# Interleaving the second block's value-row gathers with the third block's key-row dots, with the vector engine's side work re-timed

A Trainium2 kernel in raw Bass, reviewed for correctness before it was run.

## The reference

~~~python
import math
import jax, jax.numpy as jnp
from jax import lax
import numpy as np
D_MODEL = 1024
BATCH = 1
SEQ = 512
DEPTH = 1
DEC_BATCH = 8
DEC_SEQ = 1
PAST_LEN = 4096
PAGE_SIZE = 128
MLA_HEADS = 8
MLA_NOPE = 64
MLA_ROPE = 32
MLA_V = 64
KV_RANK = 128
ROPE_THETA = 10000.0
FOX_HEADS = 8
FOX_DIM = 64
D_MIX = MLA_HEADS * MLA_V + FOX_HEADS * FOX_DIM
Q_BLOCK = 128
SPLITS = (MLA_HEADS * MLA_NOPE, MLA_HEADS * MLA_ROPE, KV_RANK, MLA_ROPE,
          FOX_HEADS * FOX_DIM, FOX_HEADS * FOX_DIM, FOX_HEADS * FOX_DIM, FOX_HEADS)
D_IN_PROJ = MLA_HEADS * (MLA_NOPE + MLA_ROPE) + KV_RANK + MLA_ROPE + 3 * FOX_HEADS * FOX_DIM + FOX_HEADS
PEER_HEADS = 8
PEER_KEYS = 128
PEER_EXPERTS = PEER_KEYS * PEER_KEYS
PEER_DKEY = 256
PEER_TOPK = 16
PEER_BLOCK = 128
NORM_EPS = 1e-6
NEG_INF = -1e30
kernel_name = 'hybrid_mla_fox_peer_step'
def rmsnorm(x, g):
    x32 = x.astype(jnp.float32)
    y = x32 * lax.rsqrt(jnp.mean(x32 * x32, axis=-1, keepdims=True) + NORM_EPS)
    return (y * g.astype(jnp.float32)).astype(x.dtype)
def rope(x, pos):
    half = MLA_ROPE // 2
    inv = jnp.power(ROPE_THETA, -jnp.arange(half, dtype=jnp.float32) / half)
    ang = pos.astype(jnp.float32)[:, None] * inv
    if x.ndim == 4:
        ang = ang[:, None, :]
    cos, sin = jnp.cos(ang), jnp.sin(ang)
    x32 = x.astype(jnp.float32)
    x1, x2 = x32[..., :half], x32[..., half:]
    return jnp.concatenate([x1 * cos - x2 * sin, x1 * sin + x2 * cos], axis=-1).astype(x.dtype)
def causal_block_attention(q_parts, k_parts, v, q_pos, k_pos, scale, c_q=None, c_k=None):
    B, T, H, _ = q_parts[0].shape
    qb = min(Q_BLOCK, T)
    nb = T // qb
    def blocks(a):
        return jnp.swapaxes(a.reshape((B, nb, qb) + a.shape[2:]), 0, 1)
    xs = (tuple(blocks(q) for q in q_parts), q_pos.reshape(nb, qb))
    if c_q is not None:
        xs = xs + (blocks(c_q),)
        ck = jnp.transpose(c_k, (0, 2, 1))[:, :, None, :]
    def one_block(args):
        qs, pos = args[0], args[1]
        s = None
        for qi, ki in zip(qs, k_parts):
            spec = 'bqhd,bsd->bhqs' if ki.ndim == 3 else 'bqhd,bshd->bhqs'
            term = jnp.einsum(spec, qi, ki, preferred_element_type=jnp.float32)
            s = term if s is None else s + term
        s = s * scale
        if c_q is not None:
            s = s + jnp.transpose(args[2].astype(jnp.float32), (0, 2, 1))[..., None] - ck
        mask = k_pos[None, :] <= pos[:, None]
        s = jnp.where(mask[None, None], s, NEG_INF)
        p = jax.nn.softmax(s, axis=-1)
        return jnp.einsum('bhqs,bshd->bqhd', p.astype(v.dtype), v)
    out = lax.map(one_block, xs)
    return jnp.swapaxes(out, 0, 1).reshape(B, T, H, v.shape[-1])
def token_mixers(xn, past, w_in, b_forget, g_q_nope, g_q_pe, g_ckv, g_k_pe, w_ukv, g_k_nope,
                 g_fox_q, g_fox_k, g_out_mla, g_out_fox, w_o):
    B, T, _ = xn.shape
    n_past = 0 if past is None else past[0].shape[1]
    pos = n_past + jnp.arange(T, dtype=jnp.int32)
    proj = jnp.einsum('btd,de->bte', xn, w_in)
    split_points = np.cumsum(SPLITS)[:-1].tolist()
    q_nope, q_pe, ckv, kpe, fq, fk, fv, f_logit = jnp.split(proj, split_points, axis=-1)
    q_nope = rmsnorm(q_nope.reshape(B, T, MLA_HEADS, MLA_NOPE), g_q_nope)
    q_pe = rope(rmsnorm(q_pe.reshape(B, T, MLA_HEADS, MLA_ROPE), g_q_pe), pos)
    ckv = rmsnorm(ckv, g_ckv)
    kpe = rope(rmsnorm(kpe, g_k_pe), pos)
    fq = rmsnorm(fq.reshape(B, T, FOX_HEADS, FOX_DIM), g_fox_q)
    fk = rmsnorm(fk.reshape(B, T, FOX_HEADS, FOX_DIM), g_fox_k)
    fv = fv.reshape(B, T, FOX_HEADS, FOX_DIM)
    logf = jax.nn.log_sigmoid((f_logit + b_forget).astype(jnp.float32))
    if past is None:
        ckv_all, kpe_all, fk_all, fv_all, logf_all = ckv, kpe, fk, fv, logf
    else:
        p_ckv, p_kpe, p_fk, p_fv, p_logf = past
        ckv_all = jnp.concatenate([p_ckv, ckv], axis=1)
        kpe_all = jnp.concatenate([p_kpe, kpe], axis=1)
        fk_all = jnp.concatenate([p_fk, fk], axis=1)
        fv_all = jnp.concatenate([p_fv, fv], axis=1)
        logf_all = jnp.concatenate([p_logf.astype(jnp.float32), logf], axis=1)
    S = n_past + T
    k_pos = jnp.arange(S, dtype=jnp.int32)
    kv = jnp.einsum('bsr,re->bse', ckv_all, w_ukv).reshape(B, S, MLA_HEADS, MLA_NOPE + MLA_V)
    k_nope = rmsnorm(kv[..., :MLA_NOPE], g_k_nope)
    v_mla = kv[..., MLA_NOPE:]
    o_mla = causal_block_attention((q_nope, q_pe), (k_nope, kpe_all), v_mla, pos, k_pos,
                                   (MLA_NOPE + MLA_ROPE) ** -0.5)
    c = jnp.cumsum(logf_all.astype(jnp.float32), axis=1)
    o_fox = causal_block_attention((fq,), (fk_all,), fv_all, pos, k_pos, FOX_DIM ** -0.5,
                                   c_q=c[:, n_past:], c_k=c)
    mixed = jnp.concatenate([rmsnorm(o_mla.reshape(B, T, MLA_HEADS * MLA_V), g_out_mla),
                             rmsnorm(o_fox.reshape(B, T, FOX_HEADS * FOX_DIM), g_out_fox)], axis=-1)
    out = jnp.einsum('bte,ed->btd', mixed, w_o)
    return out, (ckv, kpe, fk, fv, logf)
def peer_ffn(xn, w_peer_q, peer_sub_keys, peer_u, peer_v):
    B, T, D = xn.shape
    N = B * T
    n_blocks = -(-N // PEER_BLOCK)
    pad = n_blocks * PEER_BLOCK - N
    xf = jnp.pad(xn.reshape(N, D), ((0, pad), (0, 0))).reshape(n_blocks, PEER_BLOCK, D)
    def one_block(xb):
        q = jnp.einsum('td,de->te', xb, w_peer_q).reshape(PEER_BLOCK, PEER_HEADS, 2, PEER_DKEY // 2)
        s = jnp.einsum('thpc,hpkc->thpk', q, peer_sub_keys, preferred_element_type=jnp.float32)
        top_s, top_i = lax.top_k(s, PEER_TOPK)
        cand_s = (top_s[:, :, 0, :, None] + top_s[:, :, 1, None, :]).reshape(PEER_BLOCK, PEER_HEADS, PEER_TOPK * PEER_TOPK)
        cand_i = (top_i[:, :, 0, :, None] * PEER_KEYS + top_i[:, :, 1, None, :]).reshape(PEER_BLOCK, PEER_HEADS, PEER_TOPK * PEER_TOPK)
        best_s, best_pos = lax.top_k(cand_s, PEER_TOPK)
        expert = jnp.take_along_axis(cand_i, best_pos, axis=-1)
        gate = jax.nn.softmax(best_s, axis=-1)
        u = peer_u[expert]
        act = jax.nn.gelu(jnp.einsum('thkd,td->thk', u, xb, preferred_element_type=jnp.float32), approximate=False)
        return jnp.einsum('thk,thkd->td', (gate * act).astype(peer_v.dtype), peer_v[expert])
    y = lax.map(one_block, xf).reshape(n_blocks * PEER_BLOCK, D)[:N]
    return y.reshape(B, T, D).astype(xn.dtype)
def decoder_layer(x, past, g_attn, w_in, b_forget, g_q_nope, g_q_pe, g_ckv, g_k_pe, w_ukv, g_k_nope,
                  g_fox_q, g_fox_k, g_out_mla, g_out_fox, w_o, g_ffn, w_peer_q, peer_sub_keys, peer_u, peer_v):
    mix, rows = token_mixers(rmsnorm(x, g_attn), past, w_in, b_forget, g_q_nope, g_q_pe, g_ckv, g_k_pe,
                             w_ukv, g_k_nope, g_fox_q, g_fox_k, g_out_mla, g_out_fox, w_o)
    h = x + mix
    y = h + peer_ffn(rmsnorm(h, g_ffn), w_peer_q, peer_sub_keys, peer_u, peer_v)
    return y, rows
def setup_inputs(seed: int = 0) -> dict:
    key = jax.random.key(seed)
    k = jax.random.split(key, 32)
    f32 = jnp.float32
    def nrm(i, shape, scale):
        return scale * jax.random.normal(k[i], shape, f32)
    def gain(i, shape):
        return 1.0 + 0.1 * jax.random.normal(k[i], shape, f32)
    n_pages = PAST_LEN // PAGE_SIZE
    n_used = DEC_BATCH * n_pages
    n_pool = n_used + n_used // 4
    page_table = jax.random.permutation(k[7], n_pool)[:n_used].reshape(DEC_BATCH, n_pages).astype(jnp.int32)
    pool = (DEPTH, n_pool, PAGE_SIZE)
    return {
        'x_prompt': nrm(0, (BATCH, SEQ, D_MODEL), 1.0),
        'x_sample': nrm(1, (DEC_BATCH, DEC_SEQ, D_MODEL), 1.0),
        'cache_mla_latent': nrm(2, pool + (KV_RANK,), 1.0),
        'cache_mla_kpe': nrm(3, pool + (MLA_ROPE,), 1.0),
        'cache_fox_k': nrm(4, pool + (FOX_HEADS, FOX_DIM), 1.0),
        'cache_fox_v': nrm(5, pool + (FOX_HEADS, FOX_DIM), 1.0),
        'cache_fox_logf': jax.nn.log_sigmoid(3.0 + jax.random.normal(k[6], pool + (FOX_HEADS,), f32)),
        'page_table': page_table,
        'g_attn': gain(8, (DEPTH, D_MODEL)),
        'w_in': nrm(9, (DEPTH, D_MODEL, D_IN_PROJ), D_MODEL ** -0.5),
        'b_forget': jnp.linspace(1.0, 6.0, FOX_HEADS, dtype=f32)[None, :] + nrm(10, (DEPTH, FOX_HEADS), 0.1),
        'g_q_nope': gain(11, (DEPTH, MLA_NOPE)),
        'g_q_pe': gain(12, (DEPTH, MLA_ROPE)),
        'g_ckv': gain(13, (DEPTH, KV_RANK)),
        'g_k_pe': gain(14, (DEPTH, MLA_ROPE)),
        'w_ukv': nrm(15, (DEPTH, KV_RANK, MLA_HEADS * (MLA_NOPE + MLA_V)), KV_RANK ** -0.5),
        'g_k_nope': gain(16, (DEPTH, MLA_NOPE)),
        'g_fox_q': gain(17, (DEPTH, FOX_DIM)),
        'g_fox_k': gain(18, (DEPTH, FOX_DIM)),
        'g_out_mla': gain(19, (DEPTH, MLA_HEADS * MLA_V)),
        'g_out_fox': gain(20, (DEPTH, FOX_HEADS * FOX_DIM)),
        'w_o': nrm(21, (DEPTH, D_MIX, D_MODEL), D_MIX ** -0.5),
        'g_ffn': gain(22, (DEPTH, D_MODEL)),
        'w_peer_q': nrm(23, (DEPTH, D_MODEL, PEER_HEADS * PEER_DKEY), D_MODEL ** -0.5),
        'peer_sub_keys': nrm(24, (DEPTH, PEER_HEADS, 2, PEER_KEYS, PEER_DKEY // 2), (PEER_DKEY // 2) ** -0.5),
        'peer_u': nrm(25, (DEPTH, PEER_EXPERTS, D_MODEL), D_MODEL ** -0.5),
        'peer_v': nrm(26, (DEPTH, PEER_EXPERTS, D_MODEL), PEER_HEADS ** -0.5),
    }
def reference(x_prompt, x_sample, cache_mla_latent, cache_mla_kpe, cache_fox_k, cache_fox_v, cache_fox_logf,
              page_table, g_attn, w_in, b_forget, g_q_nope, g_q_pe, g_ckv, g_k_pe, w_ukv, g_k_nope,
              g_fox_q, g_fox_k, g_out_mla, g_out_fox, w_o, g_ffn, w_peer_q, peer_sub_keys, peer_u, peer_v):
    def gather(cache):
        g = cache[page_table]
        return g.reshape((g.shape[0], g.shape[1] * g.shape[2]) + g.shape[3:])
    y_prompt, y_sample = x_prompt, x_sample
    prompt_rows, sample_rows = [], []
    for l in range(DEPTH):
        lw = (g_attn[l], w_in[l], b_forget[l], g_q_nope[l], g_q_pe[l], g_ckv[l], g_k_pe[l], w_ukv[l],
              g_k_nope[l], g_fox_q[l], g_fox_k[l], g_out_mla[l], g_out_fox[l], w_o[l], g_ffn[l],
              w_peer_q[l], peer_sub_keys[l], peer_u[l], peer_v[l])
        y_prompt, rows_p = decoder_layer(y_prompt, None, *lw)
        past = (gather(cache_mla_latent[l]), gather(cache_mla_kpe[l]), gather(cache_fox_k[l]),
                gather(cache_fox_v[l]), gather(cache_fox_logf[l]))
        y_sample, rows_s = decoder_layer(y_sample, past, *lw)
        prompt_rows.append(rows_p)
        sample_rows.append(rows_s)
    lat_p, kpe_p, fk_p, fv_p, lf_p = [jnp.stack([r[i] for r in prompt_rows]) for i in range(5)]
    lat_s, kpe_s, fk_s, fv_s, lf_s = [jnp.stack([r[i] for r in sample_rows]) for i in range(5)]
    return (y_prompt, y_sample, lat_p, kpe_p, fk_p, fv_p, lf_p, lat_s, kpe_s, fk_s, fv_s, lf_s)
_drawn_inputs = setup_inputs
def setup_inputs(seed=0):
    import zlib
    import numpy as np
    out = dict(_drawn_inputs(seed))
    spreads = {}
    factors = {}
    for name, (base, spread) in spreads.items():
        noise = np.random.default_rng([zlib.crc32(name.encode()), seed]).standard_normal(out[name].shape)
        drawn = base * np.exp(spread * noise) if base else spread * noise
        out[name] = __import__('jax').numpy.asarray(drawn.astype(out[name].dtype))
    for name, factor in factors.items():
        out[name] = (out[name] * factor).astype(out[name].dtype)
    return out
~~~

## The kernel before

This version passed the check below.

Parts that the change does not touch are left out, as marked.

~~~python
from contextlib import ExitStack
import numpy as np
import concourse.bass as bass
from concourse import mybir
ALU = mybir.AluOpType
ACT = mybir.ActivationFunctionType
AX = mybir.AxisListType
F32 = mybir.dt.float32
U32 = mybir.dt.uint32
I32 = mybir.dt.int32
P = 128
D = 1024
DC = D // P
T = 512
NB = T // P
BD = 8
PAST = 4096
PAGE = 128
NPG = PAST // PAGE
H = 8
NOPE = 64
RP = 32
VD = 64
R = 128
FD = 64
KM = NOPE + RP
KF = FD + 2
QW = H * (KM + KF)
WIN = 2472
PHEADS = 8
NHP = 2 * PHEADS
TOPK = 16
SLOTS = PHEADS * TOPK
EPS = 1e-6
S_MLA = float(KM) ** -0.5
S_FOX = float(FD) ** -0.5
NEG = -1e30
RING = 8
KU = 4
NU = 2 * NPG
NCH = 8
CW = PAST // NCH
K_U1, K_V1, K_U2, K_V2 = range(0, 17), range(17, 32), range(32, 60), range(60, 64)
S_U, S_V = 106, 119
LEAD = [72, 128, 128]
V_V2, V_U3 = range(0, 17), range(17, NPG)
HPG = [4, 2, 1, 1]
NG = [16 // m for m in HPG]
GB = [sum(NG[:b]) for b in range(NB)]
NGROUPS = sum(NG)
TAIL_QPE, TAIL_CKV, TAIL_KPE, TAIL_F = 0, 256, 384, 416
TAIL = 424
G_QN, G_QPE, G_CKV, G_KPE, G_KN, G_FQ, G_FK, G_BF = 0, 64, 96, 224, 256, 320, 384, 448
GS = 456
C_ID, C_MASK, C_TRI, C_ONES, C_COS, C_SIN, C_DIM, C_IOTA, C_END = 0, 128, 256, 384, 512, 592, 672, 706, 722
E_HM, E_BT, E_B, E_VE, E_PAR, E_MOD, E_END = 0, 256, 384, 392, 1416, 1418, 1420
def build(nc, x_prompt, x_sample, w_in, w_k, w_v, w_kT, w_o, w_q, sub_keys, gains, g_cols, g_ffn, consts, dec_consts,
          pages, page_rows, kt_pool, kpe_pool, vn_pool, logf_pool, peer_u, peer_v,
          y_prompt, y_sample, lat_p, kpe_p, fk_p, fv_p, lf_p, lat_s, kpe_s, fk_s, fv_s, lf_s):
    ctx = ExitStack()
    with ctx:
        def sb(name, shape, dt=F32):
            return ctx.enter_context(nc.sbuf_tensor(name, shape, dt))
        def sem(name):
            return ctx.enter_context(nc.semaphore(name))
        h_dram = nc.dram_tensor("h_scratch", (NB * P + BD, D), F32, kind="Internal").ap()
        qs_dram = nc.dram_tensor("q_scratch", (BD, QW), F32, kind="Internal").ap()
        ks_dram = nc.dram_tensor("k_scratch", (BD, QW), F32, kind="Internal").ap()
        vs_dram = nc.dram_tensor("v_scratch", (BD, H * FD), F32, kind="Internal").ap()
        cs_dram = nc.dram_tensor("c_scratch", (BD, R), F32, kind="Internal").ap()
        KB = 256
        arena = sb("arena", [P, 184 * KB])
        def part(kib, n):
            a = int(kib * KB)
            return arena[:, a:a + n]
        KT = part(0, 16 * T).rearrange("p (h t) -> p h t", h=16)
        V = part(32, NB * D).rearrange("p (b n) -> p b n", b=NB)
        QT = [part(48 + 8 * b, 16 * P).rearrange("p (h t) -> p h t", h=16) for b in range(NB)]
        win = part(80, DC * WIN).rearrange("p (c n) -> p c n", c=DC)
        xn_flat = [part(157.25, D), part(161.25, D)]
        xn = [x.rearrange("p (c t) -> p c t", c=DC) for x in xn_flat]
        wk = part(165.25, 512)
        wv = part(167.25, 512)
        pe9 = part(169.25, 288).rearrange("p (h d) -> p h d", h=9)
        rp9 = part(170.375, 288).rearrange("p (h d) -> p h d", h=9)
        rt = part(171.5, 288).rearrange("p (i h d) -> p i h d", i=2, h=9)
        Qk = part(172.625, QW)
        Kk = part(177.6875, QW)
        x_first = part(48, D)
        Vs = part(66, 512)
        sq = [part(72, 2048)] * NB + [part(157.25, 2048)]
        wo_ch = [part(80 + 4 * c, D) if c < 4 else part(128 + 4 * (c - 4), D) for c in range(DC)]
        wq_quarter = [part(96, DC * 512).rearrange("p (c n) -> p c n", c=DC),
                      part(112, DC * 512).rearrange("p (c n) -> p c n", c=DC)]
        skT_first = part(148, NHP * P).rearrange("p (g k) -> p g k", g=NHP)
        qpT_first = part(48, NHP * P).rearrange("p (g t) -> p g t", g=NHP)
        xn2 = part(144, NB * D).rearrange("p (b n) -> p b n", b=NB)
        wq = part(0, DC * 2048).rearrange("p (c n) -> p c n", c=DC)
        qrows = part(64, NHP * P)
        xT2 = part(72, D)
        qpT = part(80, NHP * P).rearrange("p (g t) -> p g t", g=NHP)
        skT = part(88, NHP * P).rearrange("p (g k) -> p g k", g=NHP)
        sc = part(160, 3 * NHP * P).rearrange("p (i g k) -> p i g k", i=3, g=NHP)
        ring = part(96, RING * D).rearrange("p (s n) -> p s n", s=RING)
        W32 = part(128, 4 * 32 * 32).rearrange("p (j c m) -> p j c m", j=4, c=32)
        SA = part(0, PAST)
        CB = part(16, 2 * 3 * CW).rearrange("p (i k n) -> p i k n", i=2, k=3)
        r0d = part(28, 2 * CW).rearrange("p (i n) -> p i n", i=2)
        kbuf = part(32, KU * 4 * 640).rearrange("p (i j n) -> p i j n", i=KU, j=4)
        sqd = part(72, 1024).rearrange("p (i n) -> p i n", i=2)
        pTd = part(76, 256).rearrange("p (i n) -> p i n", i=2)
        dcon = part(77, E_END)
        qpz = part(82.625, 64).rearrange("p (i m) -> p i m", i=2)
        wkd = part(83, 512)
        wkTd = part(85, 512).rearrange("p (q r) -> p q r", q=4)
        qz = part(87, 5 * BD * 32).rearrange("p (c b m) -> p c b m", c=5, b=BD)
        kpb = part(92, KU * P).rearrange("p (i n) -> p i n", i=KU)
        dsm = part(94, 512)
        KS = part(0, QW)[0:BD, :]
        QK = part(5.25, 16 * KM)[0:BD, :]
        QN = part(11.5, 1024)[0:BD, :]
        QS = part(16, QW)[0:BD, :]
        qTd = part(22, 8 * BD).rearrange("p (c b) -> p c b", c=8)
        qbd = part(22.25, 4 * 16).rearrange("p (q m) -> p q m", q=4)
        qpT8 = part(22.5, 8 * BD).rearrange("p (h b) -> p h b", h=8)
        WO_S = [16, 20, 24, 32, 36, 40, 44, 48]
        wo_s = [part(k, D) for k in WO_S]
        WQ_S = [160, 168, 176, 0, 8, 52, 60, 144]
        wq_s = [part(k, 2048) for k in WQ_S]
        skT_s = part(152, 2048).rearrange("p (g k) -> p g k", g=NHP)
        oX = part(83, 512)
        qrow = oX
        oL = part(85, 128)
        oLT = part(85.5, 128)
        mxs = part(87, D)
        xTs = part(91, 64).rearrange("p (c t) -> p c t", c=DC)
        qTs = part(91.25, 128).rearrange("p (g t) -> p g t", g=NHP)
        wvs = part(28, 512)
        xs2 = part(16, D)[0:BD, :]
        selT = part(68, D)[0:BD, :].rearrange("p (t m) -> p t m", t=BD)
        oY = part(89, 512)
        w8 = part(30, 64)
        pself = part(86, P)[0:BD, :]
        LG = part(168, PAST)
        lgf = dsm[:, 320:352]
        lgi = dsm[:, 352:384].bitcast(U32)
        prow = dsm[:, 384:416].bitcast(I32)
        Wd = W32[:, :, :, :].rearrange("p j c m -> p j (c m)")[:, :, 0:1024:33]
        QKB = [7, 5, 6, 7, 5, 6, 7, 5]
        KVB = [5, 5, 5, 5, 2]
        OPB = [5, 6, 6, 6]
        XB = [5, 2, 2, 2]
        RB = [[4, 5, 6, 4], [4, 5, 2, 3], [4, 5, 2, 3], [4, 5, 2, 3]]
        def s_bank(b, gi):
            return 2 + gi % 2 if b else 7
        def p_bank(b, gi):
            return 4 + gi % 2 if b else 6
        hs = part(72, D)
        hb = sb("hb", [P, D])
        gf = sb("gf", [P, D])
        con = sb("con", [P, C_END])
        gs = sb("gs", [P, GS])
        gT = sb("gT", [P, 2 * DC])
        ssa = sb("ssa", [P, 4])
        ssh = sb("ssh", [P, NB])
        ssv = sb("ssv", [P, 34])
        lnv = sb("lnv", [P, 34])
        r0v = sb("r0v", [P, 34])
        rv = sb("rv", [P, 34])
        tv = sb("tv", [P, 34])
        ckvn = sb("ckvn", [P, R])
        eidf = sb("eidf", [P, SLOTS])
        lf = sb("lf", [P, 5, H])
        fz = sb("fz", [P, 4, H])
        nmx = sb("nmx", [P, 16])
        rs = sb("rs", [P, 2, 16])
        eidx = sb("eidx", [P, SLOTS], U32)
        idxT = sb("idxT", [P, P], U32)
        gate = sb("gate", [P, 2, SLOTS])
        acc = sb("acc", [P, SLOTS])
        ckvT = acc
        topv = sb("topv", [P, NHP, TOPK])
        topi = sb("topi", [P, NHP, TOPK], U32)
        topf = sb("topf", [P, NHP, TOPK])
        mrep = sb("mrep", [P, 256])
        ptab = sb("ptab", [1, BD * NPG], I32)
        idxS = sb("idxS", [P, BD], U32)
        ps = ctx.enter_context(nc.psum_tensor("ps", [P, 8, 512], F32))
        ident = con[:, C_ID:C_ID + P]
        h_of = [hb[:, :], part(48, D), part(52, D), hb[:, :]]
        x_of = [hb[:, :], x_first, hb[:, :], hb[:, :], hb[:, :]]
        Pm = [part(161.25, 1024)] + [part(168, 1024)] * 3
        Pm = [x.rearrange("p (i n) -> p i n", i=2) for x in Pm]
        PT = [x.rearrange("p (i n) -> p i n", i=2) for x in [hb[:, :]] + [part(172, 1024)] * 3]
        mx = [part(72, D)] + [part(176, D)] * 3
        mix_flat = [part(76, D)] + [part(180, D)] * 3
        mixT = [x.rearrange("p (c t) -> p c t", c=DC) for x in mix_flat]
        const_in = sem("const_in")
        const2_in = sem("const2_in")
        win_in = [sem(f"win_in{c}") for c in range(DC)]
        win_used = sem("win_used")
        wq_first_in = [sem(f"wq_first_in{i}") for i in range(4)]
        wq_in = sem("wq_in")
        wo_in = sem("wo_in")
        wo_late_in = sem("wo_late_in")
        sk_in = sem("sk_in")
        sk_late_in = sem("sk_late_in")
        x_in = sem("x_in")
        x_first_in = sem("x_first_in")
        h_in = sem("h_in")
        h_made = sem("h_made")
        x_late_in = [sem("x_late_in1"), sem("x_late_in2")]
        h_stored = [sem(f"h_stored{b}") for b in range(NB)]
        stored = sem("stored")
        rows_out = sem("rows_out")
# ... lines 216 to 329 left out
        ROWS = [P] * NB + [BD]
        SBLK = NB
        PROJ_ORDER = [3, 2, 4, 0, 1]
        ORDER = [SBLK] + list(range(NB))
# ... lines 334 to 338 left out
        SEQ = [("u", 0, k) for k in range(P)]
        for b in range(NB - 1):
            SEQ += [("v", b, k) for k in range(LEAD[b])]
            for k in range(P):
                SEQ.append(("u", b + 1, k))
                if LEAD[b] + k < P:
                    SEQ.append(("v", b, LEAD[b] + k))
        for k in range(P):
            if S_U <= k < S_U + BD:
# ... lines 348 to 351 left out
        PLACE = {row: r for r, row in enumerate(SEQ)}
# ... lines 353 to 540 left out
        def _(act):
            steps = [0, 0, 0]
            LN_EXP = "natural_log_exp_and_others"
# ... lines 544 to 842 left out
        def _(dve):
            count = {"step": 0, "rms": 0, "ssq": 0, "sq": 0}
            V_ = nc.vector
# ... lines 846 to 1112 left out
            def open_gates(b):
# ... lines 1114 to 1116 left out
                V_.tensor_tensor(g3, g3, bc(fz[0:n, 0, :], n, PHEADS, TOPK), ALU.subtract).then_inc(gexp_in, 1)
            def finish_gates(b):
                n = ROWS[b]
                g3 = gate[0:n, b % 2, :].rearrange("p (h k) -> p h k", h=PHEADS)
# ... lines 1121 to 1124 left out
            def scores_of(b):
                return lambda hp: sc[:, b % 3, hp, :]
            def copy_idxT(b):
                n = ROWS[b]
                dve.wait_ge(idx_ps, b + 1)
# ... lines 1130 to 1140 left out
                V_.tensor_copy(dsm[0:BD, 16:24], lf[0:BD, SBLK, :])
                V_.memset(dsm[0:BD, 24:32], 0.0)
                V_.memset(dsm[:, 43:44], EPS)
                V_.tensor_copy(heads(QN[:, 0:512], BD), qf[:, :, 0:FD])
                V_.tensor_tensor(heads(QN[:, 512:1024], BD), qm[:, :, 0:NOPE], gb(G_KN, BD, H, NOPE), ALU.mult)
                V_.memset(qz, 0.0)
                V_.memset(qpz, 0.0)
                V_.memset(qbd, 0.0).then_inc(dq_done, 1)
                dve.wait_ge(dq_done, 1)
                for i in range(2):
                    m = dsm[0:BD, 64 + 128 * i:192 + 128 * i].rearrange("p (b r) -> p b r", b=BD)
                    last = V_.tensor_tensor(m, dcon[0:BD, E_BT:E_BT + P].rearrange("p (b r) -> p b r", b=BD),
                                            dsm[0:BD, 16 * i:16 * i + 16].unsqueeze(1).to_broadcast([BD, BD, 16]),
                                            ALU.mult)
                last.then_inc(dq_in, 1)
            def decode_queries_2():
                dve.wait_ge(d_sb, 1)
                for half in range(2):
                    hs_ = slice(64 * half, 64 * half + 64)
                    last = V_.tensor_copy(qbd[hs_, :, 8 * half:8 * half + 8], qTd[hs_, 4:8, :])
                last.then_inc(dq_in, 1)
                for half in range(2):
                    hs_ = slice(64 * half, 64 * half + 64)
                    for p2 in range(2):
                        for c in range(4):
                            m = 16 * p2 + 2 * c + half
                            V_.tensor_copy(qz[hs_, c, p2::2, m:m + 1], qTd[hs_, c, p2::2].unsqueeze(2))
                for p2 in range(2):
                    for j in range(4):
                        V_.tensor_copy(qpz[32 * j:32 * j + RP, p2, 16 * p2 + 8:16 * p2 + 16],
                                       qpT8[32 * j:32 * j + RP, :, 2 * j + p2])
                dve.wait_ge(d_ps, 2)
                V_.tensor_copy(dsm[:, 32:34], ps[:, 6, 128:130])
                for q in range(4):
                    for half in range(2):
                        for p2 in range(2):
                            m = 16 * p2 + 8 + 2 * q + half
                            a = 256 + 16 * q + 8 * half
                            last = V_.tensor_copy(qz[:, 4, p2::2, m:m + 1],
                                                  ps[:, 6, a + p2:a + 8:2].unsqueeze(2))
                last.then_inc(dq_done, 1)
            def u_dots(b, lo, hi, between):
                for k in range(lo, hi):
                    for f in between.get(k, []):
                        f()
                    q = row_of("u", b, k)
                    dve.wait_ge(g[q % RING], 16 * (q // RING + 1))
                    rows = heads(ring[:, q % RING, :], P, 2)
                    x = heads(xn2[:, b, :], P, 2)
                    V_.tensor_tensor_reduce(rows, rows, x, 1.0, 0.0, ALU.mult, ALU.add,
                                            acc[:, k:k + 1]).then_inc(u_used, 1)
            def u_phase(b, between, first=0, last=None):
                u_dots(b, first, SLOTS, between)
                if last:
                    last()
                dve.wait_ge(gates_done, b + 1)
                dve.wait_ge(gelu_done, b + 1)
                V_.tensor_tensor(acc[:, :], acc[:, :], gate[:, b % 2, :], ALU.mult).then_inc(w_done, 1)
                dve.wait_ge(w_ps, b + 1)
                if b:
                    dve.wait_ge(v_used, P * b)
                V_.tensor_copy(Wd, ps[:, 7, 0:P].rearrange("p (j c) -> p j c", j=4)).then_inc(W_done, 1)
            def add_y(b):
                dve.wait_ge(v_used, P * (b + 1))
                dve.wait_ge(h_in, 16 * (b + 1))
                for i in range(2):
                    last = V_.tensor_tensor(hb[:, i * 512:(i + 1) * 512], ps[:, i, :],
                                            hb[:, i * 512:(i + 1) * 512], ALU.add)
                last.then_inc(y_done, 1)
            def zero_W():
                dve.wait_ge(op_ps, NB)
                step(V_.memset(W32[:, :, :, :].rearrange("p j c m -> p (j c m)"), 0.0))
            def combine_chunk(c):
                dve.wait_ge(chunk_r0, c + 1)
                A, B, R2, r0 = CB[:, c % 2, 0, :], CB[:, c % 2, 1, :], CB[:, c % 2, 2, :], r0d[:, c % 2, :]
                step(V_.tensor_scalar(R2, R2, 1.0 / NOPE, EPS, ALU.mult, ALU.add))
                step(V_.tensor_tensor(R2, R2, r0, ALU.mult))
                step(V_.tensor_tensor(R2, R2, r0, ALU.mult))
                step(V_.tensor_scalar(R2, R2, -0.5, 1.5, ALU.mult, ALU.add))
                step(V_.tensor_tensor(R2, R2, r0, ALU.mult))
                step(V_.tensor_tensor(B, B, R2, ALU.mult))
                V_.tensor_tensor(SA[:, c * CW:(c + 1) * CW], A, B, ALU.add).then_inc(chunk_done, 1)
            def decays(i):
                dve.wait_ge(lg_gathered, 16 * NPG // 2 * (i + 1))
                own = LG[:, i * PAST // 2:(i + 1) * PAST // 2]
                step(V_.tensor_tensor_scan(own, con[:, C_ONES:C_ONES + 1].to_broadcast([P, PAST // 2]), own,
                                           LG[:, PAST // 2 - 1:PAST // 2] if i else 0.0, ALU.mult, ALU.add))
            def total_decay():
                step(V_.tensor_tensor(dsm[:, 37:38], LG[:, PAST - 1:PAST], dsm[:, 33:34], ALU.add))
            def soften_1():
                dve.wait_ge(chunk_done, NCH)
                step(V_.tensor_tensor_reduce(SA, SA, LG, 1.0, -3e38, ALU.subtract, ALU.max, dsm[:, 38:39]))
                step(V_.tensor_tensor(dsm[:, 38:39], dsm[:, 38:39], dsm[:, 37:38], ALU.add))
                step(V_.tensor_tensor(dsm[:, 38:39], dsm[:, 38:39], dsm[:, 32:33], ALU.max))
                step(V_.tensor_scalar(dsm[:, 34:35], dsm[:, 38:39], -1.0, None, ALU.mult))
                V_.tensor_tensor(dsm[:, 44:45], dsm[:, 34:35], dsm[:, 37:38], ALU.add).then_inc(soft_max, 1)
            def soften_2():
                dve.wait_ge(soft_exp, 1)
                V_.tensor_scalar(dsm[:, 48:56], dcon[:, E_B:E_B + BD], dsm[:, 35:36], None,
                                 ALU.mult).then_inc(dq_done, 1)
                step(V_.tensor_tensor(dsm[:, 39:40], dsm[:, 36:37], dsm[:, 35:36], ALU.add))
                step(V_.reciprocal(dsm[:, 40:41], dsm[:, 39:40]))
                V_.tensor_tensor(dsm[:, 41:42], dsm[:, 40:41], dcon[:, E_PAR:E_PAR + 1], ALU.mult)
                step(V_.tensor_tensor(dsm[:, 42:43], dsm[:, 40:41], dcon[:, E_PAR + 1:E_PAR + 2], ALU.mult))
                dve.wait_ge(pd_ps, 1)
                V_.tensor_copy(pself, ps[0:BD, 2, 256:384]).then_inc(dq_done, 1)
            def log_gate_rows():
                step(V_.tensor_copy(lgf, prow))
                step(V_.tensor_scalar(lgf, lgf, 16.0, dcon[:, E_MOD:E_MOD + 1], ALU.mult, ALU.add))
                V_.tensor_copy(lgi, lgf).then_inc(lg_in, 1)
            def scores_landed(b, i):
                dve.wait_ge(sc_done, 4 * b + i + 1)
            def top_subkeys_of(b):
                for i in range(4):
                    scores_landed(b, i)
                    top_subkeys(b, scores_of(b), 4 * i, 4 * i + 4)
            def best_keys(i, between=None):
                scores_landed(0, i)
                top_subkeys(0, scores_of(0), 4 * i, 4 * i + 4)
                top_experts(0, 2 * i, 2, top_part if i < 3 else top_done, between)
            best_keys(0)
            best_keys(1)
            max_scores(1, 0)
            max_scores(1, 1)
            u_dots(0, 0, 4, {})
            max_scores(1, 2)
            best_keys(2, lambda: u_dots(0, 4, 8, {}))
            max_scores(1, 3)
            max_scores(1, 4)
            u_dots(0, 8, 12, {})
            max_scores(1, 5)
            best_keys(3, lambda: u_dots(0, 12, 16, {}))
            max_scores(1, 6)
            max_scores(1, 7)
            open_gates(0)
            beside_dots = {}
            def at(k, f):
                beside_dots.setdefault(k, []).append(f)
            after_max = {2: {1: lambda: mixture(1), 2: mixture_mean, 3: lambda: mixture_scale(1),
                             6: lambda: mixture_gain(1), 15: lambda: add_x(1)},
                         3: {1: lambda: mixture(2), 2: mixture_mean, 3: lambda: mixture_scale(2),
                             5: lambda: h_mean(1), 7: lambda: (norm2(1), mixture_gain(2)), 15: lambda: add_x(2)}}
            for b in (2, 3):
                for gi in range(16):
                    k = 17 + gi + max(0, gi - 5) if b == 2 else 45 + 2 * gi
                    at(k, lambda b=b, gi=gi: max_scores(b, gi))
                    if gi in after_max[b]:
                        at(k, after_max[b][gi])
            at(78, lambda: mixture(3))
            at(80, mixture_mean)
            at(82, lambda: mixture_scale(3))
            at(84, lambda: h_mean(2))
            at(86, lambda: (norm2(2), mixture_gain(3)))
            at(101, lambda: add_x(3))
            at(103, lambda: h_mean(3))
            at(105, lambda: norm2(3))
            at(109, lambda: copy_idxT(0))
            at(112, lambda: finish_gates(0))
            u_phase(0, beside_dots, 16, zero_W)
            top_subkeys_of(1)
            top_experts(1)
            open_gates(1)
            u_phase(1, {64: [lambda: add_y(0)], 68: [lambda: copy_idxT(1)], 72: [lambda: finish_gates(1)],
                        76: [decode_queries_1], 82: [decode_queries_2], 88: [log_gate_rows]})
            combine_chunk(0)
            top_subkeys_of(2)
            top_experts(2)
            open_gates(2)
            combine_chunk(1)
            combine_chunk(2)
            u_phase(2, {4: [lambda: decays(0)], 6: [lambda: combine_chunk(3)], 8: [lambda: add_y(1)],
                        16: [lambda: copy_idxT(2)], 32: [lambda: finish_gates(2)], 46: [lambda: combine_chunk(4)],
                        56: [lambda: decays(1), total_decay], 78: [lambda: combine_chunk(5)],
                        112: [lambda: combine_chunk(6)]})
            top_subkeys_of(3)
            top_experts(3)
            open_gates(3)
            combine_chunk(7)
            soften_1()
            soften_2()
            u_phase(3, {8: [lambda: add_y(2)], 16: [lambda: copy_idxT(3)], 32: [lambda: finish_gates(3)]})
            dve.wait_ge(k_used, 4 * NPG)
            step(V_.scalar_tensor_tensor(oX, ps[:, 4, :], dsm[:, 41:42], dcon[:, E_VE:E_VE + 512], ALU.mult, ALU.mult))
            step(V_.scalar_tensor_tensor(oY, ps[:, 5, :], dsm[:, 42:43], dcon[:, E_VE + 512:E_VE + 1024],
                                         ALU.mult, ALU.mult))
            V_.tensor_tensor(oX, oX, oY, ALU.add)
            step(V_.tensor_scalar(oL, ps[:, 6, 0:P], dsm[:, 41:42], None, ALU.mult))
            V_.scalar_tensor_tensor(oL, ps[:, 6, P:2 * P], dsm[:, 42:43], oL, ALU.mult, ALU.add).then_inc(oL_done, 1)
            dve.wait_ge(d_ps, 3)
            V_.tensor_copy(mxs[0:BD, 0:512], ps[0:BD, 3, :])
            V_.tensor_copy(mxs[0:BD, 512:1024], ps[0:BD, 2, :]).then_inc(dm_done, 1)
            rms_of(BD, ssa[0:BD, 1:3], 512)
            V_.tensor_scalar(mxs[0:BD, 0:512], mxs[0:BD, 0:512], rv[0:BD, 0:1], None, ALU.mult)
            V_.tensor_scalar(mxs[0:BD, 512:1024], mxs[0:BD, 512:1024], rv[0:BD, 1:2], None,
                             ALU.mult).then_inc(s_xn, 1)
            dve.wait_ge(s_tr, 1)
            V_.tensor_tensor(xTs, ps[:, 7, 0:64].rearrange("p (c t) -> p c t", c=DC),
                             gT[:, DC:2 * DC].unsqueeze(2).to_broadcast([P, DC, BD]), ALU.mult).then_inc(s_mT, 1)
            dve.wait_ge(s_op, 1)
            dve.wait_ge(sx_in, 16)
            for i in range(2):
                last = V_.tensor_tensor(hs[0:BD, i * 512:(i + 1) * 512], ps[0:BD, 2 + i, :],
                                        hs[0:BD, i * 512:(i + 1) * 512], ALU.add)
            last.then_inc(s_h, 1)
            rms_of(BD, ssa[0:BD, 3:4], D)
            V_.scalar_tensor_tensor(xs2, hs[0:BD, :], rv[0:BD, 0:1], gf[0:BD, :], ALU.mult, ALU.mult).then_inc(s_xn, 1)
            V_.tensor_copy(selT, ident[0:BD, 0:BD].unsqueeze(2).to_broadcast([BD, BD, P])).then_inc(selT_done, 1)
            dve.wait_ge(s_sc, 1)
            top_subkeys(SBLK, lambda hp: ps[0:BD, 2 + hp // 4, P * (hp % 4):P * (hp % 4) + P], 0, 16)
            top_experts(SBLK)
            open_gates(SBLK)
            finish_gates(SBLK)
            copy_idxT(SBLK)
            V_.tensor_copy(dsm[:, 56:64], ps[:, 7, 8:16]).then_inc(s_gT, 1)
            for k in range(BD):
                q = row_of("su", SBLK, k)
                dve.wait_ge(g[q % RING], 16 * (q // RING + 1))
                dve.wait_ge(s_xb, k + 1)
                V_.tensor_tensor_reduce(heads(ring[:, q % RING, :], P, 2), heads(ring[:, q % RING, :], P, 2),
                                        ps[:, 2 + 2 * (k % 2):4 + 2 * (k % 2), :], 1.0, 0.0, ALU.mult, ALU.add,
                                        acc[:, k:k + 1]).then_inc(s_u, 1)
            step(V_.memset(w8, 0.0))
            dve.wait_ge(s_gelu, 1)
            V_.tensor_tensor(w8[:, 0:64:9], acc[:, 0:BD], dsm[:, 56:64], ALU.mult).then_inc(s_w, 1)
            dve.wait_ge(s_v, 1)
            for i in range(2):
                last = V_.tensor_tensor(hs[0:BD, i * 512:(i + 1) * 512], ps[0:BD, 4 + i, :],
                                        hs[0:BD, i * 512:(i + 1) * 512], ALU.add)
            last.then_inc(s_y, 1)
            add_y(3)
        @block.tensor
        def _(pe):
            T_ = nc.tensor
            pe.wait_ge(const_in, 16 * 3)
            def transposes(src, banks, n, done):
                for c in range(DC):
                    last = T_.transpose(ps[:, banks[c // 4], (c % 4) * n:(c % 4) * n + n],
                                        src[0:n, c * P:(c + 1) * P], ident[0:n, 0:n])
                last.then_inc(done, 1)
            def turn_x(t):
                pe.wait_ge(x_norm, t + 1)
                if t == 1:
                    pe.wait_ge(xnT_done, 1)
                transposes(x_of[t], (5, 6), ROWS[ORDER[t]], x_tr)
            def project_in(t, i, c):
                n = ROWS[ORDER[t]]
                w = 512 if i < 4 else TAIL
                ins = T_.matmul(ps[0:n, i, 0:w], xn[t % 2][:, c, 0:n], win[:, c, 512 * i:512 * i + w],
                                start=(c == 0), stop=(c == DC - 1))
                if c == DC - 1:
                    ins.then_inc(proj_ps, 1)
                return ins
            def turn_latents_in(t):
                n = ROWS[ORDER[t]]
                pe.wait_ge(ckv_done, t + 1)
                T_.transpose(ps[:, 7, 0:n], ckvn[0:n, :], ident[0:n, 0:n]).then_inc(ckv_ps, 1)
            def expand_latents(t):
                b = ORDER[t]
                n = ROWS[b]
                pe.wait_ge(ckvT_done, t + 1)
                last = T_.matmul(ps[0:n, KVB[t], :], ckvT[:, 0:n], wk, start=True, stop=True)
                if b < NB:
                    last = T_.matmul(ps[0:n, KVB[t] + 1, :], ckvT[:, 0:n], wv, start=True, stop=True)
                last.then_inc(kv_ps, 1)
            def sum_decays(b):
                pe.wait_ge(lf_done, b + 2)
                pe.wait_ge(ckvT_done, b + 2)
                for a in range(b + 1):
                    lhs = con[:, C_TRI:C_TRI + P] if a == b else con[:, C_ONES:C_ONES + P]
                    last = T_.matmul(ps[:, 7, 256:256 + H], lhs, lf[:, a, :], start=(a == 0), stop=(a == b))
                last.then_inc(c_ps, 1)
            def turn_heads(b, groups):
                for gi in groups:
                    if gi == 0:
                        pe.wait_ge(qk_done, b + 2)
                        pe.wait_ge(v_done, b + 1)
                    if b == NB - 1 and 1 <= gi < 3:
                        pe.wait_ge(sc_done, gi + 1)
                    if gi >= 3:
                        if b == NB - 1:
                            pe.wait_ge(qk_even, 4 * b + gi - 2)
                        else:
                            pe.wait_ge((qk_even, qk_odd)[(gi - 3) % 2], 4 * b + (gi - 3) // 2 + 1)
                    kd, fox = (KM, 0) if gi % 4 < 2 else (KF, 1)
                    src = Qk if gi < 4 else Kk
                    for j in range(4):
                        h = 4 * (gi % 2) + j
                        o = (H * KM if fox else 0) + h * kd
                        last = T_.transpose(ps[0:kd, QKB[gi], j * P:(j + 1) * P], src[:, o:o + kd], ident)
                    last.then_inc(qk_ps, 1)
            def heads_turned(b):
                pe.wait_ge(qk_even, 4 * (b + 1) + (4 if b == NB - 1 else 0))
                pe.wait_ge(qk_odd, 4 * min(b + 1, NB - 1))
            def scores(b, gi):
                G, w = GB[b] + gi, (b + 1) * P
                if b == 0 and gi:
                    pe.wait_ge(exp_done, gi)
                if b and G - 2 >= GB[1]:
                    pe.wait_ge(exp_done, G - 1)
                bank = s_bank(b, gi)
                for j in range(HPG[b]):
                    hh = HPG[b] * gi + j
                    kd = KM if hh < 8 else KF
                    T_.matmul(ps[:, bank, j * w:(j + 1) * w], QT[b][0:kd, hh, :], KT[0:kd, hh, 0:w],
                              start=True, stop=False, skip_group_check=True)
                    last = T_.matmul(ps[:, bank, j * w + b * P:(j + 1) * w], ident, con[:, C_MASK:C_MASK + P],
                                     start=False, stop=True, skip_group_check=True)
                last.then_inc(s_ps, 1)
            def turn(b, gi):
                G = GB[b] + gi
                pe.wait_ge(exp_done, G + 1)
                if b == 0 and gi:
                    pe.wait_ge(pT_done, gi)
                if b == 1 and gi == 0:
                    pe.wait_ge(sc_done, 4)
                if b and G - 2 >= GB[1]:
                    pe.wait_ge(pT_done, G - 1)
                for a in range(HPG[b] * (b + 1)):
                    last = T_.transpose(ps[:, p_bank(b, gi), a * P:(a + 1) * P], Pm[b][:, G % 2, a * P:(a + 1) * P],
                                        ident)
                last.then_inc(pT_ps, 1)
            def values(b, gi):
                G = GB[b] + gi
                pe.wait_ge(pT_done, G + 1)
                if b == 0 and gi:
                    pe.wait_ge(o_read, gi)
                if b > 1 and gi == 0:
                    pe.wait_ge(mx_done, b)
                for j in range(HPG[b]):
                    hh = HPG[b] * gi + j
                    bank, o = (hh // 8, VD * (hh % 8)) if b else (5, VD * j)
                    for a in range(b + 1):
                        i = j * (b + 1) + a
                        last = T_.matmul(ps[:, bank, o:o + VD], PT[b][:, G % 2, i * P:(i + 1) * P],
                                         V[:, a, VD * hh:VD * hh + VD], start=(a == 0), stop=(a == b))
                last.then_inc(o_ps, 1)
            def turn_mixture(b):
                pe.wait_ge(m_norm, b + 1)
                if b > 1:
                    pe.wait_ge(h_made, b)
                transposes(mx[b], (6, 7), P, m_tr)
            def project_out(b, lo=0, hi=2 * DC):
                if lo == 0:
# ... lines 1484 to 1925 left out
_OUTS = [
# ... lines 1927 to 1929 left out
_FLAT = [(T, D), (BD, D), (T, R), (T, RP), (T, H * FD), (T, H * FD), (T, H),
         (BD, R), (BD, RP), (BD, H * FD), (BD, H * FD), (BD, H)]
_NAMES = ["y_prompt", "y_sample", "lat_p", "kpe_p", "fk_p", "fv_p", "lf_p", "lat_s", "kpe_s", "fk_s", "fv_s", "lf_s"]
# ... lines 1933 to 1996 left out
def kernel(**inputs):
# ... lines 1998 to 2001 left out
    args = {k: nc.dram_tensor(k, a.shape, mybir.dt.from_np(a.dtype), kind="ExternalInput").ap()
            for k, a in arrays.items()}
    for name, shape in zip(_NAMES, _FLAT):
        args[name] = nc.dram_tensor(name, shape, F32, kind="ExternalOutput").ap()
# ... lines 2006 to 2009 left out
~~~

## The change

The change lets the value rows of block 1 overlap the u rows of block 2. Only the first 80 v rows now go ahead of `u(2, 0)`, and the other 48 alternate with u rows in the shared gather ring, as block 0 already does with `LEAD[0] = 72`. The tensor engine then accumulates the tail of v(1) while the vector engine runs the dots of block 2. The work that needs v(1) finished (`add_y(1)`, `copy_idxT(2)`, `finish_gates(2)`) and later decode work move to later dots, so the vector engine does not wait early in the phase.

~~~diff
--- before.py
+++ after.py
@@ -41,9 +41,9 @@
 NCH = 8
 CW = PAST // NCH
 K_U1, K_V1, K_U2, K_V2 = range(0, 17), range(17, 32), range(32, 60), range(60, 64)
 S_U, S_V = 106, 119
-LEAD = [72, 128, 128]
+LEAD = [72, 80, 128]
 V_V2, V_U3 = range(0, 17), range(17, NPG)
 HPG = [4, 2, 1, 1]
 NG = [16 // m for m in HPG]
 GB = [sum(NG[:b]) for b in range(NB)]
@@ -1307,11 +1307,11 @@
             top_experts(2)
             open_gates(2)
             combine_chunk(1)
             combine_chunk(2)
-            u_phase(2, {4: [lambda: decays(0)], 6: [lambda: combine_chunk(3)], 8: [lambda: add_y(1)],
-                        16: [lambda: copy_idxT(2)], 32: [lambda: finish_gates(2)], 46: [lambda: combine_chunk(4)],
-                        56: [lambda: decays(1), total_decay], 78: [lambda: combine_chunk(5)],
+            u_phase(2, {4: [lambda: decays(0)], 6: [lambda: combine_chunk(3)], 56: [lambda: add_y(1)],
+                        60: [lambda: copy_idxT(2)], 64: [lambda: finish_gates(2)], 66: [lambda: combine_chunk(4)],
+                        72: [lambda: decays(1), total_decay], 78: [lambda: combine_chunk(5)],
                         112: [lambda: combine_chunk(6)]})
             top_subkeys_of(3)
             top_experts(3)
             open_gates(3)
~~~

## The check

The check is the build for the chip, then a run in the instruction-level simulator with its race detector on. The run must end, and the outputs must be finite and agree with the reference within bounds. The ways it can end:

A. it passes
B. a data race: two accesses to the same memory (SBUF, PSUM or DRAM) that nothing orders, a PSUM bank conflict among them
C. a semaphore race: a wait that different increments can meet, or an increment or clear that is not ordered with a wait and can change what the wait sees
D. deadlock or hang: instructions wait on each other for ever, whether the build finds the cycle, the simulator stops, or the run times out
E. NaN or inf turns up in an output or on the way
F. wrong values: finite, but they differ from the reference by more than the check allows
G. a read of memory that was never written or still holds another tile's data, or an access out of bounds
H. the build refuses the kernel: no space, an operand or instruction that the hardware rules do not allow, or a check of the builder such as low-precision accumulation
I. the chip stops the program with an error

## The review, before the run

**New order.** `SEQ` becomes v(1,0..79), u(2,0), v(1,80), u(2,1), v(1,81) and so on. v(1,127) sits directly after u(2,47). The ring has `RING = 8` slots, so row q cannot be gathered until row q-8 is used.

**Ring bookkeeping.** The dots take their slot and count from `q = row_of("u", b, k)` and wait for `16 * (q // RING + 1)`. `LEAD[0] = 72` already exercises this interleaving. Safe.

**idxT (one buffer).** The v(1) gathers should read it until v(1,127). `copy_idxT(2)` at 60 follows `add_y(1)` at 56, which has `dve.wait_ge(v_used, P * (b + 1))`, that is 256. v(1,127) needs only u rows up to about 47, so this wait can be met. Safe.

**W32.** The copy into `Wd` for block 2 comes after all dots and after `dve.wait_ge(v_used, P * b)`. Safe.

**PSUM banks 0 and 1, hb.** `add_y(1)` reads them after all of v(1). v(2) needs `W_done` of block 2, which comes later in DVE order. Safe.

**acc.** u(2) overwrites it only after `w_ps` of block 1 was awaited in `u_phase(1)`. Safe.

**gate.** It is double-buffered by `b % 2`. Safe.

**eidx.** `top_experts(2)` still comes before u(2,0), after all of u(1). v(1) should use `idxT`, not `eidx`. Safe.

**Before u(2,0).** `combine_chunk(2)` needs decode units up to 23, the seventh of `K_V1`. Spread over 128 v rows, that is near row 51 to 60, below 80. Safe.

**Side work in u(2).** `combine_chunk(4)` uses units 32 to 39, from `K_U2`, which should follow v(1) on the tensor engine. It moved from 46 to 66, past the end of v(1). `decays(1)` moved to 72. Chunks 5 and 6 may stall but do not block v(1).

**Least trusted: the two entries that did not move.** These are the two early ones, `4: [lambda: decays(0)]` and `6: [lambda: combine_chunk(3)]`.

- `combine_chunk(3)` runs before dot 6 and waits `chunk_r0 >= 4`.
- 64 units over 8 chunks is 8 each, so chunk 3 is units 24 to 31. Unit 31 is the last of `K_V1 = range(17, 32)`, the units run beside v(1).
- At that wait DVE has consumed u(2,0..5), and u(2,6) holds its slot. The seven slots after it take v86, u7, v87, u8, v88, u9 and v89.
- The next gather, u(2,10), reuses the slot of u(2,6), so v(1,90) cannot arrive. PE stops there in v(1).
- Fifteen units spread over 128 rows put one about every 8.5 rows, and unit 31 near row 119 or later.
- The cycle: DVE waits for ACT's chunk 3, ACT for PE's unit 31, PE for v(1,90), the gather for u(2,6)'s slot, and that slot for DVE.

Formerly all 128 v rows preceded u(2,0), so waiting at 6 was harmless.

`decays(0)` at 4 has the same shape. It waits `lg_gathered >= 256`. If any of those 16 gathers are queued beyond about v(1,87) in the ring issuer's stream, it closes an equal cycle.

The PE placement and the gather placement are not in the shown text. The old timetable argues that both are late. DVE was idle after `combine_chunk(2)` until v(1) ended, so anything ready by row 90 would naturally have gone before `u_phase(2)`. Instead both sat just after the old end of v(1). The escape is that all `K_V1` units and the first half of the log-gate gathers finish by about row 87 to 89.

**Races and numerics.** No arithmetic changes. In the ring, the new concurrency is covered by `v_used` and ring waits. A PSUM clash between v(1) and DVE work in u(2) is unlikely.

Chances: A 0.23, B 0.05, C 0.02, D 0.66, E 0.01, F 0.01, G 0.01, H 0.01, I 0.00.

Forecast: D

## The result

The version deadlocked.

~~~text
DeadlockException: Deadlock detected!
simulate(): machine quiescent with 52 timeline(s) still parked — deadlock:
  core 0 I-10768: parked on SemWait { wait: SyncWait { sync_type: semaphore, id: 194, ant_name: Some("u_used"), wait_mode: sem_ge_imm, wait_value: Some(263), wait_reg: None }, receive_overhead_ns: 8 }
  core 0 I-14103: parked on SemWait { wait: SyncWait { sync_type: semaphore, id: 217, ant_name: Some("n_ps"), wait_mode: sem_ge_imm, wait_value: Some(111), wait_reg: None }, receive_overhead_ns: 4 }
  core 0 I-16997: parked on SemWait { wait: SyncWait { sync_type: semaphore, id: 223, ant_name: Some("chunk_r0"), wait_mode: sem_ge_imm, wait_value: Some(4), wait_reg: None }, receive_overhead_ns: 7 }
  core 0 I-16999: parked on DeviceAcquire { device: Engine { engine: DVE, component: WAIT_STAGE }, role: OTHER, parts: DeviceParts { mask: 65535, mode: 0 } }
  core 0 I-17001: parked on DeviceAcquire { device: Engine { engine: DVE, component: WAIT_STAGE }, role: OTHER, parts: DeviceParts { mask: 65535, mode: 0 } }
  core 0 I-17003: parked on DeviceAcquire { device: Engine { engine: DVE, component: WAIT_STAGE }, role: OTHER, parts: DeviceParts { mask: 65535, mode: 0 } }
  core 0 I-17005: parked on DeviceAcquire { device: Engine { engine: DVE, component: WAIT_STAGE }, role: OTHER, parts: DeviceParts { mask: 65535, mode: 0 } }
  core 0 I-17007: parked on DeviceAcquire { device: Engine { engine: DVE, component: WAIT_STAGE }, role: OTHER, parts: DeviceParts { mask: 65535, mode: 0 } }
  core 0 I-17009: parked on DeviceAcquire { device: Engine { engine: DVE, component: WAIT_STAGE }, role: OTHER, parts: DeviceParts { mask: 65535, mode: 0 } }
  core 0 I-17011: parked on DeviceAcquire { device: Engine { engine: DVE, component: WAIT_STAGE }, role: OTHER, parts: DeviceParts { mask: 65535, mode: 0 } }
  core 0 I-17013: parked on DeviceAcquire { device: Engine { engine: DVE, component: WAIT_STAGE }, role: OTHER, parts: DeviceParts { mask: 65535, mode: 0 } }
  core 0 I-22042: parked on DeviceAcquire { device: Engine { engine: PE, component: WAIT_STAGE }, role: OTHER, parts: DeviceParts { mask: 65535, mode: 0 } }
  core 0 I-22042: parked on SemWait { wait: SyncWait { sync_type: semaphore, id: 191, ant_name: Some("gathered5"), wait_mode: sem_ge_imm, wait_value: Some(976), wait_reg: None }, receive_overhead_ns: 29 }
  core 0 I-22043: parked on DeviceAcquire { device: Engine { engine: PE, component: WAIT_STAGE }, role: OTHER, parts: DeviceParts { mask: 65535, mode: 0 } }
[cut]
~~~

## The repair

A later version passed the same check. Against the failing version:

~~~diff
--- before.py
+++ after.py
@@ -1302,21 +1302,21 @@
             open_gates(1)
             u_phase(1, {64: [lambda: add_y(0)], 68: [lambda: copy_idxT(1)], 72: [lambda: finish_gates(1)],
                         76: [decode_queries_1], 82: [decode_queries_2], 88: [log_gate_rows]})
             combine_chunk(0)
             top_subkeys_of(2)
             top_experts(2)
             open_gates(2)
             combine_chunk(1)
             combine_chunk(2)
-            u_phase(2, {4: [lambda: decays(0)], 6: [lambda: combine_chunk(3)], 56: [lambda: add_y(1)],
-                        60: [lambda: copy_idxT(2)], 64: [lambda: finish_gates(2)], 66: [lambda: combine_chunk(4)],
-                        72: [lambda: decays(1), total_decay], 78: [lambda: combine_chunk(5)],
+            u_phase(2, {52: [lambda: add_y(1)], 54: [lambda: copy_idxT(2)], 56: [lambda: combine_chunk(3)],
+                        60: [lambda: finish_gates(2)], 62: [lambda: decays(0)], 68: [lambda: combine_chunk(4)],
+                        74: [lambda: decays(1), total_decay], 78: [lambda: combine_chunk(5)],
                         112: [lambda: combine_chunk(6)]})
             top_subkeys_of(3)
             top_experts(3)
             open_gates(3)
             combine_chunk(7)
             soften_1()
             soften_2()
             u_phase(3, {8: [lambda: add_y(2)], 16: [lambda: copy_idxT(3)], 32: [lambda: finish_gates(3)]})
             dve.wait_ge(k_used, 4 * NPG)
~~~

## Why

**Row numbers.** The shown `SEQ` code puts 128 u rows of block 0 first, then 256 rows for `b = 0`, so v(1,0) is row 384.

- With `LEAD[1] = 80`, v(1,0..79) fill rows 384 to 463.
- After that, u(2,k) is row 464 + 2k and v(1,80+k) is row 465 + 2k, for k below 48.

**Code order.**

- On DVE, `6: [lambda: combine_chunk(3)]` runs before dot 6, and its first line is `dve.wait_ge(chunk_r0, c + 1)`, that is 4. Dot 6 comes later on the same engine and is what frees the slot of u(2,6).
- In the row order, u(2,10) is row 484 and v(1,90) is row 485. Row 484 takes slot 4, which row 476, u(2,6), still holds.

**The tool's three waits match.**

- I-16997, `chunk_r0` at 4, is DVE in `combine_chunk(3)`. DVE has done 256 + 6 = 262 dots.
- I-10768, `u_used` at 263, is the release of u(2,6), since 256 + 7 = 263. It is what the gather of row 484 needs.
- I-22042, whose other entry names PE, waits for `gathered5` at 976. Slot 5 and 976 / 16 = 61 give row 8 × 60 + 5 = 485, which is v(1,90).

So PE waits for row 485, the gathers stand before row 484 until dot 6, and dot 6 stands behind `combine_chunk(3)`. By inference (see Not settled), that wait needs work which the stalled PE has not reached.

In the earlier version v(1,127) was row 511, ahead of u(2,0) at 512. PE could finish v(1) without any dot of block 2, so a wait at dot 6 was harmless. The fault is the new `LEAD` together with the unmoved entry at 6.

**The repair.** The last v row, v(1,127), is row 559. Before it row 558, u(2,47), must be gathered, which needs row 550, u(2,43), used. As far as the ring goes, an entry at dot 44 or later may therefore wait for anything in v(1).

`56: [lambda: combine_chunk(3)]` meets that bound. It removes the cycle rather than hiding it.

- `decays(0)` moved from 4 to 62. In the failing run DVE had already passed it, since DVE was parked at the later entry. This deadlock did not require the move.
- `add_y(1)` at 52, `copy_idxT(2)` at 54, `finish_gates(2)` at 60, `combine_chunk(4)` at 68 and `decays(1)` at 74 stood past 44 in both versions. They re-time the schedule and do not break the cycle.

Moving `combine_chunk(3)` alone would be the smallest change that breaks this cycle; it was not run.

**Not settled.** The link from PE to `chunk_r0` lies in lines left out. I-14103, waiting for `n_ps` at 111, is probably ACT waiting for PE's decode results, but the message names no engine for it. Which decode unit is missing is not shown. The issuer's code is also left out; its in-order reuse of slots is inferred from `RING = 8` and the matching counts.

## On a chip

The same wait cycle would hang a chip, because it comes from semaphore counts and the program order of the engines, not from a rule of the checker. The Trainium skill's page "Debugging Trainium Hangs" lists an unsatisfiable set of semaphore waits as a cause of kernel hangs. No chip run is shown.

## The review in hindsight

The review forecast D and was right. The deciding step was to count ring slots at the unmoved entry: "u(2,6) holds its slot", and then "v(1,90) cannot arrive". The tool's `u_used` at 263 and `gathered5` at 976 are exactly those two rows.

One part did not come about. "`decays(0)` at 4 has the same shape" was offered with a condition, but DVE passed that wait in the failing run. The gathers behind `lg_gathered` are in lines left out, so the review could not close it.

The estimate "unit 31 near row 119 or later" rests on an even spread that nothing shown confirms. The run fits chunk 3 needing something that PE does after it stops at v(1,90), but does not show which unit.

The bound for the safe entries, "only u rows up to about 47", was right for the entries it was used on, but can be tightened. With in-order gathers, the shown `SEQ` and `RING` give dot 43 as the last one that must be used.

## What to carry to other kernels

When two consumers' rows are interleaved in one in-order ring, every wait on one consumer's engine becomes a possible stop for the other. For each such wait, count which rows can still be gathered with the slots held at that moment, and check that what the wait needs lies within them. After a change of interleaving, recheck the waits that did not move: the one at dot 6 was harmless under the old order and fatal under the new.
